# A change to a kernel

A Trainium2 kernel in Tile. Each change is traced through the code before it is run; then its result is given, and at the end why.

## The inputs

From the reference program:

~~~python
D_MODEL = 1024
BATCH = 1
SEQ = 1024
DEPTH = 1
GLA_HEADS = 4
GLA_DK = 64
GLA_DV = 128
GLA_QK_DIM = GLA_HEADS * GLA_DK
GLA_V_DIM = GLA_HEADS * GLA_DV
GATE_RANK = 16
GATE_NORMALIZER = 16.0
CHUNK = 64
CONV_DIM = 512
CONV_WIDTH = 3
IN_SPLITS = (GLA_QK_DIM, GLA_QK_DIM, GLA_V_DIM, GLA_V_DIM, GATE_RANK, CONV_DIM, CONV_DIM, CONV_DIM)
IN_DIM = sum(IN_SPLITS)
MIX_DIM = GLA_V_DIM + CONV_DIM
FFN_HIDDEN = int(math.ceil(8 * D_MODEL / 3 / 256) * 256)
PLE_DIM = 256
NORM_EPS = 1e-6
D_MIX = D_MODEL
HEAD_DIM = 64
W_A = D_MIX // 4
W_B = D_MIX // 4
W_C = D_MIX - W_A - W_B
N_HEADS_A = W_A // HEAD_DIM
N_Q_HEADS = W_C // HEAD_DIM
GQA_GROUP = 4
N_KV_HEADS = N_Q_HEADS // GQA_GROUP
KV_W = N_KV_HEADS * HEAD_DIM
CHUNK_2 = 128
CONV_WIDTH_2 = 31
CONV_PAD = CONV_WIDTH_2 // 2
WINDOW = 128
BLOCK = 128
N_BUCKETS = 32
MAX_DISTANCE = 128
LN_EPS = 1e-5
NEG_INF = -1e30
DEEPNORM_ALPHA = (2 * DEPTH) ** 0.25
DEEPNORM_BETA = (8 * DEPTH) ** -0.25
def setup_inputs(seed=0):
    out = dict(first_inputs(seed))
    for name, value in second_inputs(seed + 1).items():
        if name != "x":
            out[name + "_2"] = value
    return out
def setup_inputs(seed=0):
    import zlib
    import numpy as np
    out = dict(_drawn_inputs(seed))
    spreads = {}
    factors = {'b_gate': 3.565,
     'gn_g': 3.135,
     'ln3_g': 8.0,
     'ln_in_b_2': 2.77,
     'gmlp_ln_g_2': 8.0,
     'gmlp_ln_b_2': 51.005,
     'b_spatial_2': 6.169,
     'conv_b_2': 8.0,
     'conv_ln_g_2': 8.0,
     'conv_ln_b_2': 39.028,
     'attn_sink_2': 64.0,
     'rel_bias_2': 5.439,
     'post_ln_b_2': 2.737}
    for name, (base, spread) in spreads.items():
        noise = np.random.default_rng([zlib.crc32(name.encode()), seed]).standard_normal(out[name].shape)
        drawn = base * np.exp(spread * noise) if base else spread * noise
        out[name] = __import__('jax').numpy.asarray(drawn.astype(out[name].dtype))
    for name, factor in factors.items():
        out[name] = (out[name] * factor).astype(out[name].dtype)
    return out
~~~

## The kernel

This version passes the check below. Parts that the changes do not touch are left out, as marked.

~~~python
import math
from contextlib import ExitStack, contextmanager
from functools import partial
import numpy as np
import concourse.bass as bass
import concourse.tile as tile
from concourse import mybir
F32 = mybir.dt.float32
F32R = mybir.dt.float32r
U32 = mybir.dt.uint32
ACTF = mybir.ActivationFunctionType
ALU = mybir.AluOpType
PSUM = bass.MemoryType.PSUM
DRAM = bass.MemoryType.DRAM
S = 1024
D = 1024
NH = 512
FFN = 2816
NF = FFN // 128
ALPHA = 2.0 ** 0.25
GLA_LEVELS = (64, 32, 16, 8, 4, 2, 1)
N_BASE = 14
WIDTH = 1088
V_COLS = (((512, 256),), ((768, 256), (1536, 16)))
KEPT = 4
DOWN = (tuple(range(NF // 2)), tuple(range(NF // 2 - 1, -1, -1)))
VEC_ROWS = ("ln1_g", "ln2_g", "ln3_g", "lnf_g", "ln_in_g_2", "ln_in_b_2", "gn_g", "conv_w",
            "conv_b_2", "conv_ln_g_2", "conv_ln_b_2")
def constants():
# ... lines 30 to 33 left out
    for n in GLA_LEVELS:
        mid = (t // (2 * n)) * (2 * n) + n
        right = t >= mid
        cols.append(np.where(right, (s >= mid) & (s <= t), (s > t) & (s < mid)))
        masks.append(((s // (2 * n) == t // (2 * n)) & (s < mid))[:, right])
    cols.append(s <= t)
    expm = np.stack(cols, 1).astype(np.float32)
    mask = np.stack(masks, 1).astype(np.float32)
# ... lines 42 to 56 left out
class Weights:
    RAW, SPLIT = 3, 3
    def __init__(self, nc, ctx, tc, plan, dram):
        self.nc, self.plan = nc, plan
        self.pool = ctx.enter_context(tc.tile_pool(name="wts", bufs=1))
# ... lines 62 to 65 left out
        for i, (name, _, *spec) in enumerate(plan):
            key = (name, *spec)
            if key in seen:
                t = dram.tile([128, spec[1] * spec[3]], F32, name=f"low{i}")
# ... lines 70 to 72 left out
    def load(self):
        i = self.n_raw
        if i >= len(self.plan):
            return
        name, src, r0, kc, c0, m = self.plan[i]
        t = self.pool.tile([128, WIDTH], F32, tag=f"raw{i % self.RAW}", name=f"wr{i}")
        tv = t[:, :kc * m].rearrange("p (k m) -> p k m", k=kc)
        o = 0
        for c, n in ([(c0, m)] if isinstance(c0, int) else c0):
            self.nc.sync.dma_start(
                out=tv[:, :, o:o + n],
                in_=src[r0:r0 + kc * 128, c:c + n].rearrange("(k p) m -> p k m", p=128),
            )
            o += n
        self.raw[i] = t
        self.n_raw += 1
    def low_tile(self, i):
        return self.pool.tile([128, WIDTH], F32R, tag=f"lo{i % self.SPLIT}", name=f"wl{i}")
    def load_low(self, i):
        if i in self.again and i not in self.low:
            _, _, _, kc, _, m = self.plan[i]
            t = self.low[i] = self.low_tile(i)
            self.nc.sync.dma_start(out=t[:, :kc * m].bitcast(F32), in_=self.again[i])
    def keep(self):
        if self.to_keep is not None:
            i, lo = self.to_keep
            self.nc.sync.dma_start(out=self.kept[i], in_=lo.bitcast(F32))
            self.to_keep = None
    def split(self):
# ... lines 102 to 106 left out
        self.keep()
        name, src, r0, kc, c0, m = self.plan[i]
        n = kc * m
        t = self.raw.pop(i)
        hi = self.pool.tile([128, WIDTH], F32R, tag=f"hi{i % self.SPLIT}", name=f"wh{i}")
# ... lines 112 to 123 left out
    def get(self, *spec):
        i = self.n_used
        assert self.plan[i][0] == spec[0] and self.plan[i][2:] == spec[1:], (self.plan[i], spec)
        while self.n_split <= i:
            self.split()
        self.n_used += 1
        return self.done.pop(i)
    def raw_pair(self, name, *specs):
        out = []
        for spec in specs:
            i = self.n_used
            assert i == self.n_split and self.plan[i][0] == name and self.plan[i][2:] == spec, (self.plan[i], spec)
            while self.n_raw <= i:
                self.load()
            out.append(self.raw.pop(i)[:, :1024])
            self.n_used += 1
            self.n_split += 1
        return out
    def ahead(self, n=1):
        while self.n_split < min(self.n_used + n, len(self.plan)):
            self.split()
class Kernel:
    def __init__(self, tc, ctx, I, out, dbg):
        self.tc, self.nc, self.ctx, self.I, self.out, self.dbg_out = tc, tc.nc, ctx, I, out, dbg or {}
        nc = self.nc
        self.cst = ctx.enter_context(tc.tile_pool(name="cst", bufs=1))
        self.dram = ctx.enter_context(tc.tile_pool(name="scr", bufs=1, space=DRAM))
        self.wts = Weights(nc, ctx, tc, self.weight_plan(), self.dram)
        self.base = ctx.enter_context(tc.tile_pool(name="base", bufs=1))
# ... lines 153 to 155 left out
        self.tmp = ctx.enter_context(tc.tile_pool(name="tmp", bufs=1))
        self.phase = None
        self.n_tmp = {}
        self.psum = self.banks = None
        self.n_name = 0
        self.x_tiles = {}
        self.xT = self.dram.tile([2, 2, 128, 4, NH], F32, name="xT")
        self.hT = self.dram.tile([2, 2, 128, 4, NH], F32, name="hT")
        self.ppT = self.dram.tile([2, 128, 8, NH], F32, name="ppT")
        self.sT = self.dram.tile([NF, 128, 2, NH], F32, name="sT")
        self.w2s = self.dram.tile([8, 2, 128, D], F32, name="w2s")
    def name(self, s):
        self.n_name += 1
        return f"{s}_{self.n_name}"
    def slot(self, shape, dtype=F32, name="sl", base=False):
        base = base or not self.free_slots[False]
        i = self.free_slots[base].pop(0)
        t = (self.base if base else self.extra).tile(shape, dtype, tag=f"s{i}", name=self.name(name))
        self.slot_of[id(t)] = (base, i, t)
        return t
    def release(self, *tiles):
        for t in tiles:
            base, i, _ = self.slot_of.pop(id(t))
            self.free_slots[base].append(i)
    @contextmanager
    def scope(self, n_extra=0):
        pool = self.tc.tile_pool
        with pool(name=self.name("ph"), bufs=1) as phase, pool(name=self.name("ex"), bufs=1) as extra:
            self.phase, self.extra = phase, extra
            self.free_slots[False] = list(range(n_extra))
            yield
            assert len(self.free_slots[False]) == n_extra
            self.free_slots[False] = []
    @contextmanager
    def banks_by(self, **banks):
        with self.tc.tile_pool(name=self.name("ps"), bufs=1, space=PSUM) as psum:
            assert sum(banks.values()) <= 8
            self.psum, self.banks = psum, banks
            yield
    def temp(self, shape, tag, bufs=1, dtype=F32, pool=None):
        k = self.n_tmp.get(tag, 0)
        self.n_tmp[tag] = k + 1
        return (pool or self.phase).tile(shape, dtype, tag=f"{tag}{k % bufs}", name=self.name(tag))
    def t512(self, dtype=F32):
        return self.temp([128, 512], "t", 6, dtype, self.tmp)
    def psg(self, tag="g"):
        k = self.n_tmp.get("ps" + tag, 0)
        self.n_tmp["ps" + tag] = k + 1
        return self.psum.tile([128, 512], F32, tag=f"{tag}{k % self.banks[tag]}", name=self.name(tag))
    def psx(self):
        return self.psg("x")
    def dbg(self, name, ap, at=None):
        if name in self.dbg_out:
            o = self.dbg_out[name]
            self.nc.sync.dma_start(out=o if at is None else at(o), in_=ap)
    def weight_plan(self):
        I = self.I
        plan = []
        def add(name, r0, kc, c0, m):
            plan.append((name, I[name][0], r0, kc, c0, m))
        for hf in range(2):
            for c0, m in self.qk_cols():
# ... lines 218 to 224 left out
        for hf in range(2):
            for m in range(8):
                add("w_out", 0, 8, m * 128, 128)
        for i in range(2):
            add("w_ple_proj", 0, 2, i * 512, 512)
        for f in range(NF):
            add("w_gate_upffn", 0, 8, f * 128, 128)
            add("w_gate_upffn", 0, 8, FFN + f * 128, 128)
# ... lines 233 to 235 left out
        for hf in range(2):
# ... lines 237 to 247 left out
    def qk_cols():
        return ((256, 128), (384, 128), (0, 128), (128, 128))
    @staticmethod
    def rest_cols():
        cols = [1024 + 128 * i for i in range(4)]
        for i in range(4):
            cols += [2064 + 128 * i, 2576 + 128 * i, 1552 + 128 * i]
        return cols
    @staticmethod
    def in2_cols():
        cols = []
        for i in range(2):
            cols += [("bb", 1024 + 128 * i, i), ("ba", 768 + 128 * i, i)]
        cols += [("au", 0, 0), ("au", 128, 1)]
        cols += [("ag", 512, 0), ("ag", 640, 1)]
        cols += [("av", 256, 0)]
        cols += [("bg", 1280, 0), ("bg", 1408, 1)]
        cols += [("ck", 2048, 0), ("cv", 2176, 0)]
        cols += [("cq", 1536 + 128 * i, i) for i in range(4)]
        cols += [("cg", 2304 + 128 * i, i) for i in range(4)]
        return cols
    @classmethod
    def late_cols(cls):
        cols = cls.in2_cols()
        return cols[-4:] + cols[-8:-4]
    def mm3(self, ps, pairs, start=True, stop=True, more=False):
        mm = partial(self.nc.tensor.matmul, skip_group_check=True) if more else self.nc.tensor.matmul
        n = len(pairs)
        for i, ((lh, ll), (rh, rl)) in enumerate(pairs):
            mm(out=ps, lhsT=lh, rhs=rh, start=start and i == 0, stop=False)
            mm(out=ps, lhsT=lh, rhs=rl, start=False, stop=False)
            mm(out=ps, lhsT=ll, rhs=rh, start=False, stop=stop and i == n - 1)
    def gemm(self, ps, w, act, ks=None):
        wh, wl = w
        ks = range(len(act)) if ks is None else ks
        self.mm3(ps, [((wh[:, k, :], wl[:, k, :]), act[k]) for k in ks])
    def gemm_tok(self, ps, act, j, wa, wb):
        sl = slice(j * 128, (j + 1) * 128)
        self.mm3(ps, [((act[k][0][:, sl], act[k][1][:, sl]),
                       ((wa, wb)[k // 4][0][:, k % 4, :], (wa, wb)[k // 4][1][:, k % 4, :])) for k in range(8)])
    def split(self, hi, lo, src, scale=None, eng=None):
        nc = self.nc
        if scale is None:
            nc.scalar.activation(out=hi, in_=src, func=ACTF.Copy)
            (eng or nc.vector).tensor_tensor(out=lo, in0=src, in1=hi.bitcast(F32), op=ALU.subtract)
        else:
            nc.scalar.activation(out=hi, in_=src, func=ACTF.Copy, scale=scale)
            nc.vector.scalar_tensor_tensor(out=lo, in0=src, scalar=scale, in1=hi.bitcast(F32),
                                           op0=ALU.mult, op1=ALU.subtract)
    def alloc_act(self, n=8, base=False):
        tiles, chunks = [], []
        for k in range(0, n, 4):
            w = min(4, n - k)
            h = self.slot([128, w, NH], F32R, "ah", base)
            l = self.slot([128, w, NH], F32R, "al", base)
            tiles += [h, l]
            chunks += [(h[:, j, :], l[:, j, :]) for j in range(w)]
        return tiles, chunks
    def rsqrt(self, out, ps, scale, eps):
        nc = self.nc
        n = out.shape[-1]
        w = self.t512()[:, :n]
        nc.scalar.activation(out=out, in_=ps, func=ACTF.Abs_reciprocal_sqrt, scale=scale, bias=self.eps_ap(eps))
        nc.vector.tensor_scalar(out=w, in0=ps, scalar1=-0.5 * scale, scalar2=-0.5 * eps, op0=ALU.mult, op1=ALU.add)
        self.newton(out, w)
    def neg_rsqrt(self, out, ps, scale, eps):
        nc = self.nc
        w = self.t512()
        nc.scalar.activation(out=out, in_=ps, func=ACTF.Abs_reciprocal_sqrt, scale=scale, bias=self.eps_ap(eps))
        nc.scalar.activation(out=w, in_=out, func=ACTF.Square, scale=math.sqrt(0.5 * scale))
        nc.vector.scalar_tensor_tensor(out=w, in0=ps, scalar=eps / scale, in1=w, op0=ALU.add, op1=ALU.mult)
        nc.vector.scalar_tensor_tensor(out=out, in0=w, scalar=-1.5, in1=out, op0=ALU.add, op1=ALU.mult)
    def newton(self, y, w):
        nc = self.nc
        nc.vector.tensor_tensor(out=w, in0=w, in1=y, op=ALU.mult)
        nc.vector.tensor_tensor(out=w, in0=w, in1=y, op=ALU.mult)
        nc.vector.scalar_tensor_tensor(out=y, in0=w, scalar=1.5, in1=y, op0=ALU.add, op1=ALU.mult)
    def eps_ap(self, eps):
        if eps == 0.0:
            return 0.0
        return self.eps6 if eps == 1e-6 else self.eps5
    def colsum(self, ps, src, split=False, eng=None):
        mm = self.nc.tensor.matmul
        if not split:
            mm(out=ps, lhsT=self.ones, rhs=src, start=True, stop=True)
            return
        hi, lo = self.t512(F32R), self.t512(F32R)
        self.split(hi, lo, src, eng=eng)
        mm(out=ps, lhsT=self.ones_r, rhs=hi, start=True, stop=False)
        mm(out=ps, lhsT=self.ones_r, rhs=lo, start=False, stop=True)
    def load_identity(self):
        self.ident = self.cst.tile([128, 128], F32, name="ident")
        self.nc.sync.dma_start(out=self.ident, in_=self.I["c_ident"])
    def load_constants(self):
        nc, I, cst = self.nc, self.I, self.cst
        self.ones = cst.tile([128, 128], F32, name="ones")
        nc.gpsimd.memset(self.ones, 1.0)
        self.ones_r = cst.tile([128, 128], F32R, name="ones_r")
        nc.gpsimd.tensor_copy(out=self.ones_r, in_=self.ones)
        self.eps6 = cst.tile([128, 1], F32, name="eps6")
        nc.gpsimd.memset(self.eps6, 1e-6)
        self.mhalf = cst.tile([128, 1], F32, name="mhalf")
        nc.gpsimd.memset(self.mhalf, -0.5)
        self.eps5 = cst.tile([128, 1], F32, name="eps5")
        nc.gpsimd.memset(self.eps5, 1e-5)
        self.vec = cst.tile([128, 67], F32, name="vec")
        self.vec2 = cst.tile([128, 62], F32, name="vec2")
# ... lines 355 to 360 left out
        nc, I = self.nc, self.I
        rows = self.t512()
        ps = self.psx()
# ... lines 364 to 373 left out
    def load_taps(self):
        nc = self.nc
        rows = self.t512()
        ps = self.psx()
        nc.sync.dma_start(out=rows[0:62, 0:128],
                          in_=self.I["conv_w_2"][0].rearrange("a b -> (a b)").rearrange("(n p) -> n p", p=128))
        nc.tensor.transpose(ps[:, 0:62], rows[0:62, 0:128], self.ident[0:62, 0:62])
        nc.vector.tensor_copy(out=self.vec2, in_=ps[:, 0:62])
    def v(self, name, i=0):
        c = self.vcol[name] + i
        return self.vec[:, c:c + 1]
    def load_x(self, hf):
        xt, xs = [], []
        for j in range(2):
            t = self.slot([128, 2, D], F32, "x", base=True)
            for i in range(2):
                r0 = hf * NH + (2 * j + i) * 128
                self.nc.sync.dma_start(out=t[:, i, :], in_=self.I["x"][0, r0:r0 + 128, :])
                xt.append(t[:, i, :])
                if hf == 0 and len(xt) == 2:
                    self.wts.load()
            xs.append(t)
        self.x_tiles[hf] = (xt, xs)
        return xt, xs
    def norm_in(self, hf, R):
# ... lines 399 to 401 left out
        ps = [self.psg("gx"[k // 4]) for k in range(8)] if hf == 0 else None
        order = [(j, k) for j in range(4) for k in range(8)] if hf == 0 else [(j, k) for k in range(8) for j in range(4)]
        for j, k in order:
# ... lines 405 to 409 left out
            if j == 3:
                if hf == 0 and k in (0, 4):
                    self.wts.ahead(1 + k // 4)
                self.split(act[k][0], act[k][1], p, self.v("ln1_g", k))
                if hf or k == 0:
                    self.save_xT(hf, k, p)
        if hf == 0:
# ... lines 417 to 434 left out
    def save_xT(self, hf, k, p):
        o = self.t512()
        if k % 2:
            self.nc.scalar.activation(out=o, in_=p, func=ACTF.Copy)
        else:
            self.nc.vector.tensor_copy(out=o, in_=p)
        self.nc.sync.dma_start(out=self.xT[hf, k // 4, :, k % 4, :], in_=o)
    def small_rsqrt(self, ap, scale, eps):
        nc = self.nc
        nc.vector.tensor_scalar(out=ap, in0=ap, scalar1=scale, scalar2=eps, op0=ALU.mult, op1=ALU.add)
        nc.gpsimd.tensor_tensor(out=ap, in0=ap, in1=self.mhalf.to_broadcast(list(ap.shape)), op=ALU.pow)
# ... lines 446 to 478 left out
        ps = self.psx()
# ... lines 480 to 541 left out
    def gla_setup(self):
        nc, I = self.nc, self.I
# ... lines 544 to 557 left out
        self.neg_gn = self.cst.tile([128, 1], F32, name="neg_gn")
# ... lines 559 to 564 left out
    def gla(self, hf, R):
# ... lines 566 to 568 left out
        KQ = {}
        mm = nc.tensor.matmul
        def right(ap, n):
            if len(ap.shape) == 2:
                return ap.rearrange("p (b u n) -> p b u n", u=2, n=n)[:, :, 1, :]
            return ap.rearrange("p g (b u n) -> p g b u n", u=2, n=n)[:, :, :, 1, :]
        def exps(c):
# ... lines 576 to 580 left out
            for g in range(2):
                E = self.temp([128, 9, 128], "E", 2)
# ... lines 583 to 675 left out
            self.colsum(ps, sq)
            r = self.t512()
            self.neg_rsqrt(r, ps, 1.0 / 128, 1e-6)
            nc.vector.scalar_tensor_tensor(out=r, in0=raw[:, h, :], scalar=self.neg_gn, in1=r, op0=ALU.mult,
                                           op1=ALU.mult)
            nc.vector.tensor_tensor(out=g[:, h, :], in0=r, in1=g[:, h, :], op=ALU.mult)
            yield
        self.release(raw)
    def split_mix(self, R):
        mix = []
        R["mix_tiles"] = []
        for src in (R["g"], R["y"]):
            t, a = self.alloc_act(4, True)
            for f in range(4):
                self.split(a[f][0], a[f][1], src[:, f, :])
            mix += a
            R["mix_tiles"] += t
            self.release(src)
        R["mix"] = mix
    def load_xT(self, hf):
        h = [self.slot([128, 4, NH], F32, "h", base=True) for _ in range(2)]
        for i in range(2):
            self.nc.sync.dma_start(out=h[i], in_=self.xT[hf, i])
        return h
    def square_acc(self, acc, src, first, eng=None):
        nc = self.nc
        if first:
            nc.scalar.activation(out=acc, in_=src, func=ACTF.Square)
        else:
            sq = self.t512()
            nc.scalar.activation(out=sq, in_=src, func=ACTF.Square)
            (eng or nc.gpsimd).tensor_tensor(out=acc, in0=sq, in1=acc, op=ALU.add)
    def out_proj(self, hf, R, N):
        nc, W = self.nc, self.wts
        h = N["h"] = self.load_xT(hf)
        if "mix" not in R:
            self.split_mix(R)
        yield
        acc = self.stat[:, hf, :]
        for m in range(8):
            w = W.get("w_out", 0, 8, m * 128, 128)
            ps = self.psg()
            self.gemm(ps, w, R["mix"], ks=(4, 5, 6, 7, 0, 1, 2, 3))
            W.ahead()
            hm = h[m // 4][:, m % 4, :]
            nc.vector.tensor_tensor(out=hm, in0=ps, in1=hm, op=ALU.add)
            self.square_acc(acc, hm, m == 0, nc.vector)
            yield
        self.release(*R["mix_tiles"])
        N["r"] = self.norm_factor(hf, acc)
    def norm_factor(self, hf, acc):
        ps = self.psx()
        self.colsum(ps, acc, True)
        r = self.stat[:, 2 + hf, :]
        self.rsqrt(r, ps, 1.0 / D, 1e-6)
        return r
    def spill_h(self, hf, N):
        for i in range(2):
            self.nc.sync.dma_start(out=self.hT[hf, i], in_=N["h"][i])
    def operand(self, src, name):
        h = self.slot([128, 4, NH], F32R, name)
        l = self.slot([128, 4, NH], F32R, name)
        for k in range(4):
            self.split(h[:, k, :], l[:, k, :], src(k))
        return h, l
    def normed(self, N, i, k):
        hk = N["h"][i][:, k, :]
        self.nc.vector.scalar_tensor_tensor(out=hk, in0=hk, scalar=self.v("ln2_g", 4 * i + k), in1=N["r"],
                                            op0=ALU.mult, op1=ALU.mult)
        return hk
    def first_operands(self, N, A):
        for i, name in enumerate(("A11", "A12")):
            h = self.slot([128, 4, NH], F32R, name)
            l = self.slot([128, 4, NH], F32R, name)
            A[name] = (h, l)
            for k in range(4):
                self.split(h[:, k, :], l[:, k, :], self.normed(N, i, k))
                yield
    def other_operands(self, N, A):
        nc = self.nc
        a11, a12 = N[0]["h"]
        a21, a22 = N[1]["h"]
        def step(name, make):
            h = self.slot([128, 4, NH], F32R, name)
            l = self.slot([128, 4, NH], F32R, name)
            A[name] = (h, l)
            for k in range(4):
                self.split(h[:, k, :], l[:, k, :], make(k))
                yield
        def s3(k):
            self.normed(N[1], 0, k)
            t = self.t512()
            nc.vector.tensor_tensor(out=t, in0=a11[:, k, :], in1=a21[:, k, :], op=ALU.subtract)
            return t
        def s1(k):
            nc.vector.tensor_tensor(out=a21[:, k, :], in0=a21[:, k, :], in1=a22[:, k, :], op=ALU.add)
            return a21[:, k, :]
        def s2(k):
            nc.vector.tensor_tensor(out=a11[:, k, :], in0=a21[:, k, :], in1=a11[:, k, :], op=ALU.subtract)
            return a11[:, k, :]
        def s4(k):
            nc.vector.tensor_tensor(out=a12[:, k, :], in0=a12[:, k, :], in1=a11[:, k, :], op=ALU.subtract)
            return a12[:, k, :]
        yield from step("S3", s3)
        yield from step("A22", lambda k: self.normed(N[1], 1, k))
        yield from step("S1", s1)
        self.release(a22)
        yield from step("S2", s2)
        self.release(a21)
        yield from step("S4", s4)
        self.release(a11, a12)
    def ple_proj(self, pt):
        nc, W = self.nc, self.wts
        yield
        for m in range(8):
            if m % 4 == 0:
                w2 = W.get("w_ple_proj", 0, 2, m * 128, 512)
                if m == 0:
                    W.ahead()
            w = [x[:, :, m % 4 * 128:m % 4 * 128 + 128] for x in w2]
            for hf in range(2):
                ps = self.psg()
                self.gemm(ps, w, self.pT[hf])
                o = self.t512()
                nc.scalar.activation(out=o, in_=ps, func=ACTF.Copy)
                nc.sync.dma_start(out=self.ppT[hf, :, m, :], in_=o)
                yield
        self.release(*pt)
    def up_weights(self, f):
        nc, W = self.nc, self.wts
        wa, wb = W.raw_pair("w_gate_upffn", (0, 8, f * 128, 128), (0, 8, FFN + f * 128, 128))
        b11, b21, b12, b22 = wa[:, 0:512], wa[:, 512:1024], wb[:, 0:512], wb[:, 512:1024]
        if f % 2 == 0:
            tiles = [(W.pool.tile([128, WIDTH], F32R, tag=f"hi{i}", name=self.name("wh"))[:, :1024],
                      W.pool.tile([128, WIDTH], F32R, tag=f"lo{i}", name=self.name("wl"))[:, :1024]) for i in range(3)]
        else:
            if self.up_slots is None:
                self.up_slots = [self.slot([128, 2, 1024], F32R, "wo") for _ in range(3)]
            tiles = [(t[:, 0, :], t[:, 1, :]) for t in self.up_slots]
        if self.up_last is None:
            self.up_last = self.slot([128, 2, 2, 512], F32R, "w4")
        last = (self.up_last[:, f % 2, 0, :], self.up_last[:, f % 2, 1, :])
        t13 = self.temp([128, 2, 512], "sr", 2)
        t24 = self.temp([128, 2, 512], "sr", 2)
        self.split(*tiles[0], wa)
        nc.gpsimd.tensor_tensor(out=t13[:, 0, :], in0=b12, in1=b11, op=ALU.subtract)
        nc.gpsimd.tensor_tensor(out=t13[:, 1, :], in0=b22, in1=b12, op=ALU.subtract)
        nc.gpsimd.tensor_tensor(out=t24[:, 0, :], in0=b22, in1=t13[:, 0, :], op=ALU.subtract)
        self.split(*last, b22)
        self.split(*tiles[1], t13.rearrange("p a b -> p (a b)"))
        nc.gpsimd.tensor_tensor(out=t24[:, 1, :], in0=b21, in1=t24[:, 0, :], op=ALU.subtract)
        W.load()
        W.load()
        self.split(*tiles[2], t24.rearrange("p a b -> p (a b)"))
        def of(pair, i):
            return [x[:, 512 * i:512 * i + 512].rearrange("p (k m) -> p k m", k=4) for x in pair]
        return {"B11": of(tiles[0], 0), "B21": of(tiles[0], 1), "T1": of(tiles[1], 0), "T3": of(tiles[1], 1),
                "T2": of(tiles[2], 0), "T4": of(tiles[2], 1), "B22": of(last, 0)}
    def ffn_up(self, A):
        nc = self.nc
        self.up_slots = self.up_last = None
        def product(ps, a, b, more=False):
            (ah, al), (bh, bl) = A[a], B[b]
            self.mm3(ps, [((bh[:, k, :], bl[:, k, :]), (ah[:, k, :], al[:, k, :])) for k in range(4)], not more,
                     more=more)
        def copy(ps):
            t = self.t512()
            nc.scalar.activation(out=t, in_=ps, func=ACTF.Copy)
            return t
        B = self.up_weights(0)
        for f in range(NF):
            tag = "gx"[f % 2]
            X, Z, V, Y = (self.psg(tag) for _ in range(4))
            product(X, "A11", "B11")
            y1 = copy(X)
            product(Z, "S3", "T3")
            z7 = copy(Z)
            product(X, "A12", "B21", True)
            product(V, "S1", "T1")
            v5 = copy(V)
            nxt = self.up_weights(f + 1) if f + 1 < NF else None
            s1 = self.t512()
            nc.scalar.activation(out=s1, in_=X, func=ACTF.Silu)
            nc.gpsimd.tensor_tensor(out=v5, in0=v5, in1=z7, op=ALU.add)
            product(Z, "A22", "T4", True)
            product(Y, "S2", "T2")
            u2 = y1
            nc.vector.tensor_tensor(out=u2, in0=Y, in1=u2, op=ALU.add)
            s2 = z7
            nc.vector.tensor_tensor(out=s2, in0=Z, in1=u2, op=ALU.add)
            nc.scalar.activation(out=s2, in_=s2, func=ACTF.Silu)
            nc.vector.tensor_tensor(out=v5, in0=v5, in1=u2, op=ALU.add)
            product(V, "S4", "B22", True)
            nc.vector.tensor_tensor(out=v5, in0=v5, in1=s2, op=ALU.mult)
            nc.sync.dma_start(out=self.sT[f, :, 1, :], in_=v5)
            nc.vector.tensor_tensor(out=u2, in0=V, in1=u2, op=ALU.add)
            nc.vector.tensor_tensor(out=u2, in0=u2, in1=s1, op=ALU.mult)
            nc.sync.dma_start(out=self.sT[f, :, 0, :], in_=u2)
            B = nxt
            if 2 <= f < 10:
                nc.sync.dma_start(out=self.bias_scr[f - 2], in_=self.bias_row[f - 2:f - 1, :].to_broadcast([128, 512]))
        for t in A.values():
            self.release(*t)
        self.release(self.up_last, *self.up_slots)
    def ffn_down(self, N):
        nc, W = self.nc, self.wts
        kept = {}
        def chunk(k):
            if k in kept:
                return kept.pop(k)
            raw = self.temp([128, 2, NH], "sr", 2)
            nc.sync.dma_start(out=raw, in_=self.sT[k])
            s = self.slot([128, 4, NH], F32R, "s")
            self.split(s[:, 0:2, :], s[:, 2:4, :], raw)
            return s
        for hf in range(2):
            N[hf]["h"] = [self.slot([128, 4, NH], F32, "h", base=True) for _ in range(2)]
            for i in range(2):
                nc.sync.dma_start(out=N[hf]["h"][i], in_=self.hT[hf, i])
        self.stat = self.slot([128, 4, NH], F32, "stat", base=True)
        for hf in range(2):
            N[hf]["tiles"], N[hf]["act"] = [], []
        early = self.split_w2()
        for part, pairs in enumerate(DOWN):
            ps = [self.psg("gx"[i // 4]) for i in range(8)]
            nxt = [chunk(2 * pairs[0] + kk) for kk in range(2)]
            for n, j in enumerate(pairs):
                w = W.get("w_down", 256 * j, 2, part * 512, 512)
                s = nxt
                W.ahead()
                if n + 1 < len(pairs):
                    nxt = [chunk(2 * pairs[n + 1] + kk) for kk in range(2)]
                next(early, None)
                for half in range(2):
                    for kk in range(2):
                        for i in range(4 * half, 4 * half + 4):
                            m, hf = divmod(i, 2)
                            wt = [x[:, kk, m * 128:(m + 1) * 128] for x in w]
                            self.mm3(ps[i], [(wt, (s[kk][:, hf, :], s[kk][:, 2 + hf, :]))],
                                     start=n == 0 and kk == 0, stop=n == len(pairs) - 1 and kk == 1)
                for kk in range(2):
                    if part == 0 and n >= len(pairs) - KEPT:
                        kept[2 * j + kk] = s[kk]
                    else:
                        self.release(s[kk])
            for hf in range(2):
                tiles, act = self.alloc_act(4, True)
                N[hf]["tiles"] += tiles
                N[hf]["act"] += act
            for i in range(8):
                m, hf = divmod(i, 2)
                hm = N[hf]["h"][part][:, m, :]
                m += 4 * part
                nc.vector.tensor_tensor(out=hm, in0=ps[i], in1=hm, op=ALU.add)
                self.split(*N[hf]["act"][m], hm, self.v("ln3_g", m))
                self.square_acc(self.stat[:, hf, :], hm, m == 0)
        for hf in range(2):
            N[hf]["r"] = self.norm_factor(hf, self.stat[:, hf, :])
    def split_w2(self):
        nc = self.nc
        raw = self.slot([128, 2, D], F32, "w2r")
        parts = [self.slot([128, 2, D], F32R, "w2") for _ in range(2)]
        for k in range(8):
            src, dst = raw[:, k % 2, :], parts[k % 2]
            nc.sync.dma_start(out=src, in_=self.I["w_out_2"][0, k * 128:(k + 1) * 128, :])
            self.split(dst[:, 0, :], dst[:, 1, :], src)
            nc.sync.dma_start(out=self.w2s[k].rearrange("a p m -> p a m"), in_=dst.bitcast(F32))
            if k == 7:
                self.release(raw, *parts)
            yield
    def load_pT(self):
        nc = self.nc
        pt = self.slot([128, 8, 256], F32, "p")
        nc.sync.dma_start(out=pt, in_=self.I["p"][0, 0].rearrange("(j p) c -> p j c", p=128))
        self.pT = {}
        tiles = []
        for hf in range(2):
            t = self.slot([128, 4, NH], F32R, "pT")
            tiles.append(t)
            self.pT[hf] = [(t[:, k, :], t[:, 2 + k, :]) for k in range(2)]
            for k in range(2):
                ps = self.psx()
                for j in range(4):
                    nc.tensor.transpose(ps[:, j * 128:(j + 1) * 128], pt[:, 4 * hf + j, k * 128:(k + 1) * 128], self.ident)
                self.split(*self.pT[hf][k], ps)
        self.release(pt)
        return tiles
    def ple(self, hf, N):
        nc, W = self.nc, self.wts
        h, act, r = N["h"], N["act"], N["r"]
        acc_q, acc_z = self.stat[:, hf, :], self.statz[:, hf, :]
        for m in range(8):
            wg = W.get("w_ple_gate", 0, 8, m * 128, 128)
            pp = self.t512()
            nc.sync.dma_start(out=pp, in_=self.ppT[hf, :, m, :])
            pg = self.psg()
            self.gemm(pg, wg, act)
            W.ahead()
            t = self.t512()
            nc.vector.tensor_tensor(out=t, in0=pg, in1=r, op=ALU.mult)
            nc.scalar.activation(out=t, in_=t, func=ACTF.Sigmoid)
            nc.vector.tensor_tensor(out=t, in0=pp, in1=t, op=ALU.mult)
            hm = h[m // 4][:, m % 4, :]
            nc.vector.tensor_tensor(out=hm, in0=t, in1=hm, op=ALU.add)
            self.square_acc(acc_q, hm, m == 0, nc.vector)
            nc.scalar.activation(out=hm, in_=hm, func=ACTF.Copy, scale=self.v("lnf_g", m))
            if m == 0:
                nc.scalar.activation(out=acc_z, in_=hm, func=ACTF.Copy)
            else:
                nc.vector.tensor_tensor(out=acc_z, in0=hm, in1=acc_z, op=ALU.add)
            yield
        self.release(*N["tiles"])
        N["accs"] = (acc_q, acc_z)
    def norm_mid(self, hf, N):
        nc = self.nc
        h = N["h"]
        acc_q, acc_z = N["accs"]
        pz, pq = self.psx(), self.psx()
        self.colsum(pz, acc_z)
        self.colsum(pq, acc_q)
        mean = acc_z
        nc.scalar.activation(out=mean, in_=pz, func=ACTF.Copy, scale=1.0 / D)
        qs = self.stat[:, 2 + hf, :]
        nc.vector.tensor_scalar(out=qs, in0=pq, scalar1=1e-5 / D, scalar2=1e-5 * 1e-6, op0=ALU.mult, op1=ALU.add)
        acc = acc_q
        for m in range(8):
            hm = h[m // 4][:, m % 4, :]
            nc.vector.tensor_tensor(out=hm, in0=hm, in1=mean, op=ALU.subtract)
            self.square_acc(acc, hm, m == 0, nc.vector)
            yield
        pv = self.psx()
        self.colsum(pv, acc)
        nc.vector.scalar_tensor_tensor(out=qs, in0=pv, scalar=1.0 / D, in1=qs, op0=ALU.mult, op1=ALU.add)
        f = mean
        nc.scalar.activation(out=f, in_=qs, func=ACTF.Abs_reciprocal_sqrt)
        nc.vector.tensor_scalar(out=qs, in0=qs, scalar1=-0.5, scalar2=None, op0=ALU.mult)
        self.newton(f, qs)
        yield
        tiles, act = self.alloc_act(8, hf == 1)
        for m in range(8):
            hm = h[m // 4][:, m % 4, :]
            nc.vector.tensor_tensor(out=hm, in0=hm, in1=f, op=ALU.mult)
            g, b = self.v("ln_in_g_2", m), self.v("ln_in_b_2", m)
            nc.scalar.activation(out=act[m][0], in_=hm, func=ACTF.Identity, scale=g, bias=b)
            nc.scalar.activation(out=hm, in_=hm, func=ACTF.Identity, scale=g, bias=b)
            nc.vector.tensor_tensor(out=act[m][1], in0=hm, in1=act[m][0].bitcast(F32), op=ALU.subtract)
            yield
        N["tiles"], N["act"] = tiles, act
    def spill_x2(self, hf, N):
        nc = self.nc
        h = N["h"]
        for t in range(4):
            for k in range(2):
                ps = self.psx()
                for j in range(4):
                    ins = nc.tensor.transpose(ps[:, j * 128:(j + 1) * 128], h[k][:, j, t * 128:(t + 1) * 128], self.ident)
                    if j == 0:
                        self.tc.keep_in_program_order(ins)
                o = self.t512()
                nc.scalar.activation(out=o, in_=ps, func=ACTF.Copy, scale=ALPHA)
                r0 = hf * NH + t * 128
                nc.sync.dma_start(out=self.xres[r0:r0 + 128, k * 512:(k + 1) * 512], in_=o)
                yield
        self.release(*h)
    def setup2(self):
        nc, I = self.nc, self.I
        cst = self.temp
        hot = self.t512()
        nc.sync.dma_start(out=hot[0:32, :], in_=I["c_hot"])
        rb = cst([32, 8], "rb", 1, F32, self.cst)
        nc.sync.dma_start(out=rb, in_=I["rel_bias_2"])
        far = self.t512()
        nc.sync.dma_start(out=far[0:8, :], in_=I["c_far"])
        ps = self.psx()
        nc.tensor.matmul(out=ps[0:8, :], lhsT=rb, rhs=hot[0:32, :], start=True, stop=True)
        row = self.t512()
        nc.vector.tensor_tensor(out=row[0:8, :], in0=ps[0:8, :], in1=far[0:8, :], op=ALU.add)
        self.bias_row = self.dram.tile([8, 512], F32, name="bias_row")
        nc.sync.dma_start(out=self.bias_row, in_=row[0:8, :])
        scr = self.dram.tile([8, 128, 512], F32, name="bias_scr")
        self.bias_scr = scr
        self.xres = self.dram.tile([S, D], F32, name="xres")
        self.sink = cst([128, 8], "sink", 1, F32, self.cst)
        nc.sync.dma_start(out=self.sink, in_=I["attn_sink_2"].to_broadcast([128, 8]))
    def load_bias(self):
        nc = self.nc
        self.bias = [self.temp([128, 4, 384], f"bias{i}") for i in range(2)]
        for h in range(8):
            base = self.bias_scr[h, 0:1, 127:128]
            src = bass.AP(base.tensor, base.offset, [[511, 128], [1, 384]])
            nc.sync.dma_start(out=self.bias[h // 4][:, h % 4, :], in_=src)
    def after_ple(self, N):
        yield from self.norm_mid(1, N[1])
        self.release(self.stat, self.statz)
        for hf in range(2):
            yield from self.spill_x2(hf, N[hf])
    def mix2(self, N):
        nc, W, I = self.nc, self.wts, self.I
        Y = {}
        ypad = [self.slot([128, 30 + S], F32, "ypad") for _ in range(2)]
        for t in ypad:
            nc.gpsimd.memset(t[:, 0:15], 0.0)
            nc.gpsimd.memset(t[:, 15 + S:], 0.0)
        conv_steps = None
        rest = self.after_ple(N)
        self.q = self.k = None
        cols = self.in2_cols()
        order = [(c, (hf,)) for hf in range(2) for c in cols[:8]] + [(c, (0, 1)) for c in cols[8:-8]]
        order += [(c, (0,)) for c in cols[-8:]]
        for (kind, c0, i), halves in order:
            if kind == "cq" and i == 0:
                for _ in conv_steps:
                    pass
                self.conv_out(ypad)
            if kind == "av":
                self.spatial_setup()
                wa = W.get("w_in_2", 0, 4, c0, 256)
                wb = W.get("w_in_2", 512, 4, c0, 256)
                av = self.slot([128, 8, 256], F32, "av")
                for t in range(8):
                    ps = self.psg()
                    self.gemm_tok(ps[:, 0:256], N[t // 4]["act"], t % 4, wa, wb)
                    if t == 0:
                        W.ahead()
                    nc.scalar.activation(out=av[:, t, :], in_=ps[:, 0:256], func=ACTF.Gelu_apprx_tanh)
                    if t % 4 == 3:
                        self.spatial_norm(av[:, t - 3:t + 1, :])
                self.av = av
                continue
            w = W.get("w_in_2", 0, 8, c0, 128)
            for hf in halves:
                ps = self.psg()
                self.gemm(ps, w, N[hf]["act"])
                if hf == halves[0]:
                    W.ahead()
                sl = slice(hf * NH, (hf + 1) * NH)
                if kind == "bb":
                    Y[hf] = self.t512()
                    nc.scalar.activation(out=Y[hf], in_=ps, func=ACTF.Sigmoid)
                elif kind == "ba":
                    nc.vector.tensor_tensor(out=ypad[i][:, 15 + hf * NH:15 + (hf + 1) * NH], in0=ps, in1=Y[hf], op=ALU.mult)
                elif kind == "au":
                    if i == 0 and hf == 0:
                        self.au = self.slot([128, 2, S], F32, "au", base=True)
                    nc.scalar.activation(out=self.au[:, i, sl], in_=ps, func=ACTF.Gelu_apprx_tanh)
                elif kind == "ag":
                    t = self.t512()
                    nc.scalar.activation(out=t, in_=ps, func=ACTF.Silu)
                    nc.gpsimd.tensor_tensor(out=self.au[:, i, sl], in0=self.au[:, i, sl], in1=t, op=ALU.mult)
                elif kind == "bg":
                    if i == 0 and hf == 0:
                        self.bg = self.slot([128, 2, S], F32, "bg", base=True)
                    nc.scalar.activation(out=self.bg[:, i, sl], in_=ps, func=ACTF.Silu)
                elif kind == "ck":
                    if hf == 0:
                        self.kst = [self.slot([128, 2, S], F32R, "kst", base=True) for _ in range(2)]
                    for kv in range(2):
                        src = ps[64 * kv:64 * kv + 64, :]
                        khi, klo = self.kst[0][:, kv, sl], self.kst[1][:, kv, sl]
                        for d in range(2):
                            nc.scalar.activation(out=khi[64 * d:64 * d + 64], in_=src, func=ACTF.Copy)
                        for d in range(2):
                            nc.vector.tensor_tensor(out=klo[64 * d:64 * d + 64], in0=src,
                                                    in1=khi[64 * kv:64 * kv + 64].bitcast(F32), op=ALU.subtract)
                elif kind == "cv":
                    if hf == 0:
                        self.vst = self.slot([128, 8, 2, 2, 64], F32R, "vst", base=True)
                    t = self.t512()
                    nc.scalar.activation(out=t, in_=ps, func=ACTF.Copy)
                    px = self.psx()
                    for j in range(4):
                        nc.tensor.transpose(px[:, j * 128:(j + 1) * 128], t[:, j * 128:(j + 1) * 128], self.ident)
                    px = px.rearrange("p (a k d) -> p a k d", a=4, k=2)
                    self.split(self.vst[:, 4 * hf:4 * hf + 4, :, 0], self.vst[:, 4 * hf:4 * hf + 4, :, 1], px)
                elif kind == "cq":
                    if i == 0 and hf == 0:
                        self.q = [self.slot([128, 4, NH], F32, "q", base=True) for _ in range(2)]
                    nc.scalar.activation(out=self.q[0][:, i, :], in_=ps, func=ACTF.Copy, scale=0.125)
                elif kind == "cg":
                    if i == 0 and hf == 0:
                        self.cg = [self.slot([128, 4, NH], F32, "cg", base=True) for _ in range(2)]
                    nc.scalar.activation(out=self.cg[0][:, i, :], in_=ps, func=ACTF.Silu)
            if kind == "ba" and i == 1 and halves[-1] == 1:
                conv_steps = self.conv31(ypad)
            for _ in range(2 if halves[-1] else 3):
                next(rest, None)
            if conv_steps is not None and halves == (0, 1):
# ... lines 1163 to 1195 left out
    def conv_out(self, ypad):
# ... lines 1197 to 1201 left out
        for sl in halves:
            s = self.t512()
            nc.vector.tensor_tensor(out=s, in0=a[:, 0, sl], in1=a[:, 1, sl], op=ALU.add)
            sums.append(self.psx())
            self.colsum(sums[-1], s, True)
        accs = []
        for sl, ps in zip(halves, sums):
# ... lines 1209 to 1212 left out
            for ct in range(2):
                self.square_acc(acc, a[:, ct, sl], ct == 0, nc.vector)
            accs.append(self.psx())
            self.colsum(accs[-1], acc, True)
        for sl, ps in zip(halves, accs):
# ... lines 1218 to 1227 left out
        nc, I = self.nc, self.I
# ... lines 1229 to 1240 left out
        ps = self.psx()
# ... lines 1242 to 1279 left out
    def att_scores(self, c, kv):
# ... lines 1281 to 1287 left out
        for par in range(2):
# ... lines 1289 to 1293 left out
            nc.gpsimd.tensor_tensor(out=t[o], in0=src, in1=t[r].bitcast(F32), op=ALU.subtract)
            qs.append(t)
        for i in range(4):
            ps = self.psg("s")
# ... lines 1298 to 1345 left out
    def finish_setup(self):
        nc, I = self.nc, self.I
# ... lines 1348 to 1352 left out
        for k in range(8):
            if k < 3:
                hi = self.wts.pool.tile([128, D], F32R, tag=f"hi{k}", name=f"w2h{k}")
                lo = self.wts.pool.tile([128, D], F32R, tag=f"lo{k}", name=f"w2l{k}")
            elif k == 3:
                hi = self.wts.pool.tile([128, D], F32R, tag="raw1", name=f"w2h{k}")
                lo = self.wts.pool.tile([128, D], F32R, tag="raw2", name=f"w2l{k}")
# ... lines 1360 to 1362 left out
            for i, t in enumerate((hi, lo)):
                nc.sync.dma_start(out=t.bitcast(F32), in_=self.w2s[k, i])
            self.w2.append((hi, lo))
    def finish(self, c, ycs):
        nc = self.nc
        tok = slice(c * 128, (c + 1) * 128)
        if c % 2:
            res = self.wts.pool.tile([128, D], F32, tag="raw0", name=self.name("res"))
        else:
            res = self.temp([128, D], "res", 1)
        nc.sync.dma_start(out=res, in_=self.xres[tok, :])
        ps = [self.psg(), self.psg()]
        for k0, nk in ((0, 4), (4, 2), (6, 2)):
# ... lines 1376 to 1401 left out
    def run(self):
        nc = self.nc
        R = [{}, {}]
        N = [{}, {}]
        with self.banks_by(g=4, x=4):
# ... lines 1407 to 1422 left out
            with self.scope(4):
                A = {}
# ... lines 1425 to 1442 left out
        with self.banks_by(s=2, t=3, o=1, g=2), self.scope():
# ... lines 1444 to 1449 left out
            for n, (c, kv) in enumerate(units):
                if n + 1 < len(units):
                    ready.append(self.att_scores(*units[n + 1]))
                if c < 2:
                    for _ in range(2):
                        next(late, None)
                else:
# ... lines 1457 to 1462 left out
                    next(fin, None)
                ycs.append(self.att_values(c, kv, ready.pop(0)))
                if fin is not None:
                    next(fin, None)
# ... lines 1467 to 1469 left out
    def gla_all(self, R):
        for hf in range(2):
            yield from self.gla(hf, R[hf])
            yield from self.gla_norm(R[hf])
        self.split_mix(R[1])
def run_both(a, b, na, nb, only_a=False):
    ia = ib = 0
    a_on = b_on = True
    while a_on or (b_on and not only_a):
        if a_on and (not b_on or ia * nb <= ib * na):
            ia += 1
            a_on = next(a, StopIteration) is not StopIteration
        else:
            ib += 1
            b_on = next(b, StopIteration) is not StopIteration
def emit(tc, I, out, dbg=None):
    with ExitStack() as ctx:
        Kernel(tc, ctx, I, out, dbg).run()
_INS = ["x", "p", "ln1_g", "w_in", "w_gate_up", "b_gate", "conv_w", "gn_g", "w_out", "ln2_g", "w_gate_upffn",
# ... lines 1489 to 1491 left out
def kernel(**inputs):
# ... lines 1493 to 1497 left out
    aps = {
        name: nc.dram_tensor(name, a.shape, mybir.dt.from_np(a.dtype), kind="ExternalInput").ap()
        for name, a in arrays.items()
    }
    out = nc.dram_tensor("result", (1, S, D), F32, kind="ExternalOutput").ap()
# ... lines 1503 to 1507 left out
~~~

## The check

Each version is built for the chip and then run in the instruction-level simulator with its race detector on. The run must end, and the outputs must be finite and agree with the reference within bounds. A version can fail by a data race, a semaphore race, a deadlock, NaN or inf, wrong values, a read of memory that it has not written, or a refusal by the build. The simulator fills memory that was never written with NaN and refuses most reads of bytes that still belong to an earlier tile. Tile gives a tile its slot at its first write; tiles of one tag take their slots in the order in which the code first writes them, while other ready work may be reordered; a deadlock over slots is found when the kernel is built.

## Change 1, to the kernel above

~~~diff
--- before.py
+++ after.py
@@ -798,7 +798,7 @@
                 self.gemm(ps, w, self.pT[hf])
                 o = self.t512()
                 nc.scalar.activation(out=o, in_=ps, func=ACTF.Copy)
-                nc.sync.dma_start(out=self.ppT[hf, :, m, :], in_=o)
+                nc.scalar.dma_start(out=self.ppT[hf, :, m, :], in_=o)
                 yield
         self.release(*pt)
     def up_weights(self, f):
@@ -835,45 +835,58 @@
         nc = self.nc
         self.up_slots = self.up_last = None
         def product(ps, a, b, more=False):
-            (ah, al), (bh, bl) = A[a], B[b]
+            (ah, al), (bh, bl) = A[a], b
             self.mm3(ps, [((bh[:, k, :], bl[:, k, :]), (ah[:, k, :], al[:, k, :])) for k in range(4)], not more,
                      more=more)
-        def copy(ps):
-            t = self.t512()
+        def copy(ps, t=None):
+            t = t or self.t512()
             nc.scalar.activation(out=t, in_=ps, func=ACTF.Copy)
             return t
-        B = self.up_weights(0)
-        for f in range(NF):
+        def begin(f, B):
             tag = "gx"[f % 2]
             X, Z, V, Y = (self.psg(tag) for _ in range(4))
-            product(X, "A11", "B11")
-            y1 = copy(X)
-            product(Z, "S3", "T3")
+            product(X, "A11", B["B11"])
+            y1 = copy(X, self.temp([128, 512], "y1") if f == 1 else None)
+            if f < 2:
+                product(X, "A12", B["B21"], True)
+            return X, Z, V, Y, y1
+        def end(f, B, banks, nxt):
+            X, Z, V, Y, y1 = banks
+            product(Z, "S3", B["T3"])
             z7 = copy(Z)
-            product(X, "A12", "B21", True)
-            product(V, "S1", "T1")
+            if f >= 2:
+                product(X, "A12", B["B21"], True)
+            product(V, "S1", B["T1"])
             v5 = copy(V)
-            nxt = self.up_weights(f + 1) if f + 1 < NF else None
+            out = nxt()
             s1 = self.t512()
             nc.scalar.activation(out=s1, in_=X, func=ACTF.Silu)
             nc.gpsimd.tensor_tensor(out=v5, in0=v5, in1=z7, op=ALU.add)
-            product(Z, "A22", "T4", True)
-            product(Y, "S2", "T2")
+            product(Z, "A22", B["T4"], True)
+            product(Y, "S2", B["T2"])
             u2 = y1
             nc.vector.tensor_tensor(out=u2, in0=Y, in1=u2, op=ALU.add)
             s2 = z7
             nc.vector.tensor_tensor(out=s2, in0=Z, in1=u2, op=ALU.add)
             nc.scalar.activation(out=s2, in_=s2, func=ACTF.Silu)
             nc.vector.tensor_tensor(out=v5, in0=v5, in1=u2, op=ALU.add)
-            product(V, "S4", "B22", True)
+            product(V, "S4", B["B22"], True)
             nc.vector.tensor_tensor(out=v5, in0=v5, in1=s2, op=ALU.mult)
             nc.sync.dma_start(out=self.sT[f, :, 1, :], in_=v5)
             nc.vector.tensor_tensor(out=u2, in0=V, in1=u2, op=ALU.add)
             nc.vector.tensor_tensor(out=u2, in0=u2, in1=s1, op=ALU.mult)
             nc.sync.dma_start(out=self.sT[f, :, 0, :], in_=u2)
-            B = nxt
             if 2 <= f < 10:
                 nc.sync.dma_start(out=self.bias_scr[f - 2], in_=self.bias_row[f - 2:f - 1, :].to_broadcast([128, 512]))
+            return out
+        B = [self.up_weights(0)]
+        first = [begin(0, B[0])]
+        B.append(self.up_weights(1))
+        first.append(begin(1, B[1]))
+        end(0, B[0], first[0], lambda: None)
+        nxt = end(1, B[1], first[1], lambda: self.up_weights(2))
+        for f in range(2, NF):
+            nxt = end(f, nxt, begin(f, nxt), lambda: self.up_weights(f + 1) if f + 1 < NF else None)
         for t in A.values():
             self.release(*t)
         self.release(self.up_last, *self.up_slots)
@@ -1034,7 +1047,7 @@
                 o = self.t512()
                 nc.scalar.activation(out=o, in_=ps, func=ACTF.Copy, scale=ALPHA)
                 r0 = hf * NH + t * 128
-                nc.sync.dma_start(out=self.xres[r0:r0 + 128, k * 512:(k + 1) * 512], in_=o)
+                nc.scalar.dma_start(out=self.xres[r0:r0 + 128, k * 512:(k + 1) * 512], in_=o)
                 yield
         self.release(*h)
     def setup2(self):
~~~

### Trace

1. Hunks in order.
   - `ple_proj`: the store of `o` to `self.ppT[hf, :, m, :]` moves from `nc.sync` to `nc.scalar`. It touches one `t` tile and DRAM tile `ppT`.
   - `product`: it takes the weight pair itself instead of a key of `B`.
   - `copy`: it takes an optional target.
   - `begin`/`end`: the loop body is cut in two. `begin` takes four banks of `g` or `x`, runs A11·B11 and copies y1. For f < 2 it also runs A12·B21. `end` does the rest.
   - Driver: `up_weights(0)`, `begin(0)`, `up_weights(1)`, `begin(1)`, `end(0)`, `end(1)` with `up_weights(2)`, then f = 2..21.
   - New tile: `self.temp([128, 512], "y1")`, tag `y10`, in the phase pool.
   - `spill_x2`: the store to `xres` moves from `nc.sync` to `nc.scalar`.

2. `ppT` store. `o` is F32 in SBUF and `ppT` is F32 in DRAM, so there is no cast, no accumulate and no transpose. The Trainium skill's DMA page lets the ScalarE queue issue plain HWDGE copies. Could the store start before `nc.scalar.activation(out=o, ...)` has landed, both being on ACT? `o` is a pool tile, so the read after write gets a semaphore whichever queue issues it. The later read, `nc.sync.dma_start(out=pp, in_=self.ppT[hf, :, m, :])`, names the same DRAM pool tile and region, so it waits for the store's completion. The reuse of `o`'s tag six calls later waits for the store too. No race.

3. `product` and `copy`. Every call now passes `B["..."]`. The keys used are B11, B21, T3, T1, T4, T2 and B22, all in the dictionary that `up_weights` returns. With `t or self.t512()`, the f == 1 call passes a tile and the others pass None. If a tile were false in a boolean test, `t512` would replace it; whether a tile has its own truth test is not printed. An ordinary object is true, and a length of 128 would be true as well. A small doubt remains.

4. Order for f ≥ 2. The arguments of `end(f, nxt, begin(f, nxt), lambda...)` are evaluated left to right, so `begin` runs on the current weights. It emits X = A11·B11 and y1. `end` then emits Z, z7, X += A12·B21, V, v5, `nxt()`, s1 and the rest. That is the old sequence. The lambda is called inside `end`, before the loop changes f, so it builds f+1. At f = 21 it gives None, which nothing uses. For f = 1 the lambda builds weights 2, which `begin(2, nxt)` receives.

5. Accumulation for f = 0 and 1. X gets `start=True` through `not more`, is copied into y1, then receives A12·B21 with `start=False`. The copy reads X before the second product in code order, so the tracked write-after-read keeps y1 equal to A11·B11 alone. Could another `start=True` clear X's bits? The Trainium skill's PSUM page says the clearing covers one bank per written quadrant. X, Z, V and Y each fill their own 2 KiB bank. `begin(0)` takes four `g` tiles and `begin(1)` four `x` tiles, and `banks_by(g=4, x=4)` gives four tags each. The eight tiles lie in eight banks, whatever the counters' starting value. Values hold.

6. Bank reuse. `begin(2)` takes `g` tiles again. Their predecessors X0, Z0, V0, Y0 have their last readers in `end(0)`, earlier in code. `begin(3)` takes `x` tiles after `end(1)`. Z0 is first written in `end(0)`, after `begin(1)`, but `begin(1)` writes no `g` tile, so the order within each tag is the code order. No wait points backwards.

7. The `t` rotation, six tags. Let y1 of f = 0 be call n.
   - `up_weights(1)` uses `temp` with `sr` only, and `split` without a scale draws no `t` tile. `begin(1)` draws none because it passes the `y10` tile.
   - `end(0)`: z7 = n+1, v5 = n+2, s1 = n+3.
   - `end(1)`: z7 = n+4, v5 = n+5, s1 = n+6, which lands on y1 of f = 0.
   
   Is that y1 finished? Its last access is `dma_start(out=self.sT[f, :, 0, :], in_=u2)` in `end(0)`, earlier in code, so it is.
   - f = 2: y1 = n+7 (z7 of 0, done), z7 = n+8 (v5 of 0), v5 = n+9 (s1 of 0), s1 = n+10 (z7 of 1), all done.
   - A middle trip f takes m..m+3. Call m+3 falls on m-3, which is z7 of f-1, done. The last trip is the same.
   
   Had y1 of f = 1 been a `t` tile at n+1, s1 of `end(1)` would be n+7, on the tag of a y1 still to be read. `y10` removes that cycle.

8. Weight tiles. `up_weights(0)` writes `hi0..2`, `lo0..2` and half 0 of `up_last`. `up_weights(1)` writes `up_slots` and half 1. Both sets are therefore live together without sharing bytes. `up_weights(2)` runs inside `end(1)`. It takes new `hi/lo` tiles and rewrites half 0, whose last reader is `product(V, "S4", B["B22"], True)` of `end(0)`, earlier in code. `up_weights(3)` runs inside `end(2)` and rewrites `up_slots` after all of `end(1)`. The two `sr` tiles of a call are read only within that call, so `sr0` and `sr1` can be taken again by the next.

9. Raw weights. Each call pops two raws and calls `W.load()` twice. The last read of b21, in `t24[:, 1, :]`, precedes both loads, and the `split` after them reads only `t24`. Tags `raw{i%3}` are thus rewritten after their readers in code. Calling `up_weights(1)` earlier changes neither the sequence of plan entries nor that of loads.

10. Slots. `A` holds seven pairs, 14 slots, and `up_last` plus three `up_slots` make 18 = 14 base + 4 extra. `slot` is called in the same order as before, `up_last` and then `up_slots`, with no `release` between. Those slots can be ones that a11 and a12 held, so `begin(1)` may wait for S4. Does S4 wait for `begin(1)`? `other_operands` reads nothing that `ffn_up` writes. The calling lines in `run` are left out, but if `A` is complete in code before `ffn_up`, as `A[a]` at trace time requires, there is no cycle.

11. Space. The new tile adds 2048 B per partition.
    - Weights: 9 × 4352 = 39168.
    - Slots: 18 × 8192 = 147456.
    - `tmp`: 12288. `sr`: 8192.
    - Subtotal: 207104.
    - Printed constants: ident, ones and ones_r 1536; vec and vec2 padded 544; four one-column tiles 128; rb and sink 64; together 2272.
    
    The total is 209376, and 211424 with `y10`. The Trainium skill gives about 208 KiB = 212992 usable, so 1568 B stay free among the printed tiles. Parts of `__init__`, `gla_setup` and the phase's callers are left out, so the full total cannot be formed. It remains an uncertainty.

12. `xres` store. `o` is written by ACT and sent by ACT's queue, F32 to F32. The reader `nc.sync.dma_start(out=res, in_=self.xres[tok, :])` uses the same DRAM pool tile, so its wait covers both column halves. The four transposes and the ACT copy before it are unchanged. Legal and ordered.

13. Weighing. No ordering, bank or value fault was found. The riskiest new access is y1 of f = 1, live across the whole of `end(0)`; `self.temp([128, 512], "y1") if f == 1` closes it by keeping it off the `t` tags. What is left is the unseen SBUF total, for a build refusal, and less so the truth test of a tile. The forecast is a pass.

Verdict before the run: it passes the check (chance of passing: 88 in 100).

### Result

The version passed the check. It also gave the right result on a Trainium2 chip.

## Why change 1 passed

A near version deadlocked:

~~~text
DeadlockException: Deadlock detected!
Tile h_775_7042 (needed by I-7044, InstDMACopy from kernel.py::907) is waiting for a slot of tag 's8' of pool 'base' (bufs=1); all of that tag's slots are held by A12_427_3860.
Tile h_776_7043 (needed by I-7045, InstDMACopy from kernel.py::907) is waiting for a slot of tag 's0' of pool 'base' (bufs=1); all of that tag's slots are held by A12_428_3861.
Tile h_777_7046 (needed by I-7048, InstDMACopy from kernel.py::907) is waiting for a slot of tag 's1' of pool 'base' (bufs=1); all of that tag's slots are held by S3_439_3992.
[cut]
~~~

From that version to this one:

~~~diff
--- before.py
+++ after.py
@@ -839,6 +839,6 @@
             self.mm3(ps, [((bh[:, k, :], bl[:, k, :]), (ah[:, k, :], al[:, k, :])) for k in range(4)], not more,
                      more=more)
-        def copy(ps):
-            t = self.t512()
+        def copy(ps, t=None):
+            t = t or self.t512()
             nc.scalar.activation(out=t, in_=ps, func=ACTF.Copy)
             return t
@@ -847,5 +847,5 @@
             X, Z, V, Y = (self.psg(tag) for _ in range(4))
             product(X, "A11", B["B11"])
-            y1 = copy(X)
+            y1 = copy(X, self.temp([128, 512], "y1") if f == 1 else None)
             if f < 2:
                 product(X, "A12", B["B21"], True)
~~~

The easiest place to break is `y1` of f = 1. It is written in `begin(1)` and stays live through all of `end(0)` to the last store of `u2` in `end(1)`. The line that keeps it right is `y1 = copy(X, self.temp([128, 512], "y1") if f == 1 else None)`.

`t512` rotates six tags of one slot. In the near version, with `y1` of f = 0 as call n, `y1` of f = 1 is n+1, `end(0)` takes n+2 to n+4, and `end(1)` takes n+5, n+6 and n+7. So `s1` of `end(1)` needs the slot of `y1` of f = 1. That slot is freed only after `u2 = y1` has passed `in0=u2, in1=s1`, which needs `s1`. This is a closed wait. The slot rule comes from the check's text and the count from the code.

The printed part of the message names no `t` tag; the rest is cut. It shows `h` tiles waiting for slots held by A12 and S3 tiles, which `ffn_up` releases only after its last use of them. Those are likely downstream of the stuck `s1`. The two versions differ only in where this copy goes.

With the `y1` tile, `s1` of `end(1)` is n+6, on the finished `y1` of f = 0. In each later trip `s1` falls on `z7` of the trip before. The kernel before the change had that same rotation of four calls per trip.

The trace in hindsight. Step 7 decided it: it recounted the rotation and described the near version's fault, "on the tag of a y1 still to be read". Recounted, n+7 and n+1 do share a tag. The result settles the truth test of a tile in step 3, and the SBUF total of step 11, whose printed part recounts to 211424 bytes of about 208 KiB. Step 10 relied on left-out lines of `run`, and step 11 on left-out allocations.

To carry over. When a software-pipelining change makes a tile from a rotating tag outlive more iterations, count the tag's calls between its first write and last use, and check that no later tile needed by that last use lands on its slot.
